# A change to a kernel

A Trainium2 kernel in raw Bass. Each change is traced through the code before it is run; then its result is given, and at the end why.

## The inputs

From the reference program:

~~~python
D_MODEL = 1024
BATCH = 1
SEQ = 256
DEPTH = 1
DEC_BATCH = 8
DEC_SEQ = 4
PAST_LEN = 2048
PAGE_SIZE = 128
D_MIX = D_MODEL
SSD_WIDTH = D_MIX // 2
SSD_HEAD_DIM = 64
SSD_HEADS = SSD_WIDTH // SSD_HEAD_DIM
SSD_GROUPS = 2
HEADS_PER_GROUP = SSD_HEADS // SSD_GROUPS
D_STATE = 128
CONV_W = 4
CONV_DIM = SSD_WIDTH + 2 * SSD_GROUPS * D_STATE
SSD_CHUNK = 128
MLP_WIDTH = D_MIX - SSD_WIDTH
MLP_HEADS = 8
MLP_HEAD_DIM = MLP_WIDTH // MLP_HEADS
MLP_CHUNK = 128
IN_DIM = SSD_WIDTH + CONV_DIM + SSD_HEADS + 2 * MLP_WIDTH
N_EXPERTS = 32
TOP_K = 4
D_FF = D_MODEL
SWIGLU_LIMIT = 7.0
SWIGLU_ALPHA = 1.702
MOE_BLOCK = 128
PLE_DIM = 256
EPS = 1e-6
kernel_name = "hymba_ssd_chunkmlp_moe_step"
~~~

The reference program's inputs, by name, type and shape:

~~~text
x_prompt: float32 [1, 256, 1024]
x_sample: float32 [8, 4, 1024]
state_ssm: float32 [1, 8, 8, 64, 128]
state_conv: float32 [1, 8, 3, 1024]
p_prompt: float32 [1, 1, 256, 256]
p_sample: float32 [1, 8, 4, 256]
norm_mix_g: float32 [1, 1024]
w_in: float32 [1, 1024, 2568]
conv_w: float32 [1, 4, 1024]
conv_b: float32 [1, 1024]
dt_bias: float32 [1, 8]
a_log: float32 [1, 8]
d_skip: float32 [1, 8]
ssd_norm_g: float32 [1, 512]
v_norm_g: float32 [1, 512]
v_norm_b: float32 [1, 512]
w_spatial: float32 [1, 8, 128, 128]
b_spatial: float32 [1, 8, 128]
mlp_out_g: float32 [1, 512]
w_out: float32 [1, 1024, 1024]
norm_moe_g: float32 [1, 1024]
w_router: float32 [1, 1024, 32]
b_router: float32 [1, 32]
w_up: float32 [1, 32, 1024, 2048]
b_up: float32 [1, 32, 2048]
w_down: float32 [1, 32, 1024, 1024]
b_down: float32 [1, 32, 1024]
norm_ple_g: float32 [1, 1024]
w_ple_gate: float32 [1, 1024, 1024]
w_ple_proj: float32 [1, 256, 1024]
norm_final_g: float32 [1024]
~~~

## The kernel

This version passes the check below. Parts that the changes do not touch are left out, as marked.

~~~python
from contextlib import ExitStack
import concourse.bass as bass
from concourse import mybir
ALU = mybir.AluOpType
ACT = mybir.ActivationFunctionType
AX_X = mybir.AxisListType.X
F32 = mybir.dt.float32
BF16 = mybir.dt.bfloat16
I32 = mybir.dt.int32
P = 128
D = 1024
KD = D // P
T_PROMPT, B_S, L_S = 256, 8, 4
T_S = B_S * L_S
T = T_PROMPT + T_S
ROWS = [128, 128, T_S]
TOK = [slice(0, 128), slice(128, 256), slice(256, T)]
NCH = 3
ORDER = (2, 0, 1)
SSD, HEADS, HD, GROUPS, HPG, N_ST = 512, 8, 64, 2, 4, 128
CONV = 1024
MLP, MHEADS, MHD = 512, 8, 64
NE, TOPK, FF = 32, 4, 1024
# ... lines 24 to 27 left out
LIMIT, ALPHA, EPS = 7.0, 1.702, 1e-6
NEG = -1e30
# ... lines 30 to 42 stand in the diff
    jobs += [("yos", 4, 6), (("z", 1), 1, 1)]
    jobs += [(("h0T", b), 1, (2, 3, 4, 5)) for b in range(B_S)]
    jobs += [(("st", c), 1, (7, 0)) for c in range(2)]
# ... lines 46 to 53 left out
    turned = lambda c: [(("mT", c, 0), 1, more), (("mT", c, 1), 1, more)]
# ... lines 55 to 59 left out
    for name, reads, bank in jobs:
# ... lines 61 to 63 left out
        if not isinstance(bank, int):
            banks = bank or tuple(range(8))
            turn[banks] = turn.get(banks, -1) + 1
            bank = banks[turn[banks] % len(banks)]
# ... lines 68 to 71 left out
def build(nc, I, O):
    PS = plan_psum()
    ctx = ExitStack()
    with ctx:
        def sb(name, shape, dt=F32):
            return ctx.enter_context(nc.sbuf_tensor(name, shape, dt))
        def semaphores(text):
            return {n: ctx.enter_context(nc.semaphore(n)) for n in text.split()}
        ring = sb("ring", [P, 12 * 2048])
        h = sb("h", [P, NCH, D])
        aT = sb("aT", [P, KD, T])
        arena = sb("arena", [P, 21504])
        ident, upper, strict, ones, negm = (sb(n, [P, P]) for n in ("ident", "upper", "strict", "ones", "negm"))
# ... lines 85 to 89 left out
        pf = sb("pf", [P, KD, 9])
        gmoe = sb("gmoe", [P, KD])
        pb = sb("pb", [P, 3 * HEADS])
        brow = sb("brow", [P, NE])
        wrt = sb("wrt", [P, KD, NE])
# ... lines 95 to 100 left out
        bsp = sb("bsp", [P, MHEADS])
        bss = sb("bss", [T_S, MHEADS])
        decs = sb("decs", [P, 4, B_S])
        npf = sb("npf", [1, 8])
        npi = sb("npi", [1, 1], I32)
        dtr, dta, dtb, dtc, dt, av, acum, atot, eac, dec = (
# ... lines 107 to 109 left out
        ss_x, rs_x, ss_m, rs_m, ss_o, rs_o, ss_p, rs_p, ss_f, rs_f, rs_v, ss_f2 = (stat[:, n, :] for n in range(12))
        ss_g, rs_g = gstat[:, 0, :], gstat[:, 1, :]
        def view(at, *dims):
            n = 1
            for x in dims:
                n *= x
            v = arena[:, at:at + n]
            names = "abcd"[:len(dims)]
            return v.rearrange("p (%s) -> p %s" % (" ".join(names), " ".join(names)),
                               **dict(zip(names, dims))) if len(dims) > 1 else v
# ... lines 120 to 126 stand in the diff
        bmask = view(12288, B_S, N_ST)
        xd2, sel8, seq4 = view(11008, P), view(11136, HEADS), view(11144, B_S)
# ... lines 129 to 131 left out
        xp = xall[:, :, 0:T_PROMPT + 3]
        xps = xall[:, :, T_PROMPT + 3:].rearrange("p k (s b) -> p k s b", b=B_S)
        hs1, hs2 = view(14848, SSD), view(15360, SSD)
        wsp = view(14848, MHEADS, P)
        h0t = view(4864, 4, SSD)
        prow = view(15872, 1024)
# ... lines 138 to 143 left out
        dtT, bd, yoff2 = view(19456, T), view(19456, SSD), view(19456, SSD)
# ... lines 145 to 148 left out
        bsn = view(11008, P)
        lmat = [view(3840, HEADS, P), view(15872, HEADS, P)]
        lmat_s = view(19200, HEADS, T_S)[0:T_S]
        idle_rows = view(19200, 256).bitcast(BF16)
# ... lines 153 to 164 left out
        xT = aT_flat[:, 0:1024].rearrange("p (x k s) -> p x k s", x=2, k=KD)
# ... lines 166 to 183 left out
        w_xbc = ring[:, 0:8192].rearrange("p (k n) -> p k n", k=KD)
# ... lines 185 to 200 left out
        bank = [ctx.enter_context(nc.psum_tensor(f"bank{b}", [P, 512], F32)) for b in range(8)]
        bup_split = nc.dram_tensor("bup_split", [3, NE, 2 * FF + D], BF16, kind="Internal").ap()
        bank_full = [ctx.enter_context(nc.semaphore(f"bank_full{b}")) for b in range(8)]
        bank_free = [ctx.enter_context(nc.semaphore(f"bank_free{b}")) for b in range(8)]
# ... lines 205 to 215 stand in the diff
        w_full = [ctx.enter_context(nc.semaphore(f"w_full{s}")) for s in range(N_BUFS)]
        s_full = [ctx.enter_context(nc.semaphore(f"s_full{s}")) for s in range(2)]
# ... lines 218 to 222 left out
        def filled(eng, name):
            b, full, _, _ = PS[name]
            eng.wait_ge(bank_full[b], full)
            return bank[b]
        def stored(eng, name):
            b, _, _, after = PS[name]
            eng.wait_ge(bank_free[b], after)
# ... lines 230 to 236 left out
        def freed(name):
            return bank_free[PS[name][0]]
# ... lines 239 to 241 left out
        N_CONST = 9
        CV_ROWS = T_S + (L_S + 3) * B_S
        CH = [(c, hf) for c in range(NCH) for hf in range(2)]
        hs3 = lambda ap: ap.rearrange("p (h d) -> p h d", d=HD)
        def over(ap, shape):
            return ap.unsqueeze(2).to_broadcast(shape)
        block = ctx.enter_context(nc.Block())
        @block.sync
        def _(sp):
            xr = I["x_prompt"].rearrange("a (c p) d -> p (a c) d", p=P)
# ... lines 252 to 264 stand in the diff
            sp.dma_start(w_zuv[0], w_in[:, :, 0:SSD]).then_inc(S["z_in"], 16)
            bu = I["b_up"][0].rearrange("e (q n) -> (e q) n", n=512)
            sp.dma_start(bup_f[:, 0:512], bu).then_inc(S["bup_in"], 16)
            sp.dma_start(bup_f[:, 512:768], I["b_down"][0].rearrange("e (q n) -> (e q) n", n=256)).then_inc(S["bup_in"], 16)
            sp.dma_start(w_zuv[1], w_in[:, :, o + HEADS:o + HEADS + MLP]).then_inc(S["u_in"], 16)
            sp.dma_start(w_zuv[2], w_in[:, :, o + HEADS + MLP:o + HEADS + 2 * MLP]).then_inc(S["v_in"], 16)
            sp.dma_start(vgb[:, 0, :], I["v_norm_g"][0].partition_broadcast(P)).then_inc(S["vgb_in"], 16)
            sp.dma_start(vgb[:, 1, :], I["v_norm_b"][0].partition_broadcast(P)).then_inc(S["vgb_in"], 16)
            sp.dma_start(wrt[:, :, :], I["w_router"][0].rearrange("(k p) n -> p k n", p=P)).then_inc(S["wrt_in"], 16)
# ... lines 274 to 276 left out
            sp.dma_start(h0, I["state_ssm"][0].rearrange("b h q n -> b (h q) n").rearrange("b (t p) n -> p b t n", p=P))\
              .then_inc(S["h0_in"], 16)
# ... lines 279 to 343 left out
            for n, c in enumerate(ORDER):
                for hf in range(2):
                    half = slice(512 * hf, 512 * hf + 512)
                    sp.wait_ge(S["yo_ok"], 2 * n + hf + 1)
                    if c < 2:
                        sp.dma_start(ypr[:, c, half], yout[:, c, half]).then_inc(S["y_out"], 16)
                    else:
                        sp.dma_start(O["y_sample"].rearrange("b s d -> (b s) d")[:, half], yout[0:T_S, 2, half])\
                          .then_inc(S["y_out"], 16)
            sp.wait_ge(S["y_out"], 32 * NCH)
        @block.gpsimd
        def _(pool):
            n_done = [0]
            def step(ins):
# ... lines 358 to 366 stand in the diff
            pool.memset(xp[:, :, 0:3], 0.0).then_inc(S["pads"], 1)
            step(pool.memset(ones[:, :], 1.0))
            pool.affine_select(out=upper[:, :], in_=ones[:, :], compare_op=ALU.is_ge, fill=0.0,
                               base=0, pattern=[[1, P]], channel_multiplier=-1).then_inc(S["consts"], 1)
            pool.affine_select(out=strict[:, :], in_=ones[:, :], compare_op=ALU.is_ge, fill=0.0,
                               base=-1, pattern=[[1, P]], channel_multiplier=-1).then_inc(S["consts"], 1)
            step(pool.memset(negm[:, :], 0.0))
            pool.affine_select(out=negm[:, :], in_=negm[:, :], compare_op=ALU.is_ge, fill=NEG,
                               base=0, pattern=[[1, P]], channel_multiplier=-1).then_inc(S["consts"], 1)
# ... lines 376 to 383 left out
            pool.tensor_scalar(negm_s[:, :], upper_s[:, :], -1.0, -NEG, ALU.add, ALU.mult).then_inc(S["consts"], 1)
            step(pool.affine_select(out=seq_s[:, :], in_=ones[0:T_S, 0:B_S], compare_op=ALU.is_ge, fill=0.0, base=0,
                                    pattern=[[-L_S, B_S]], channel_multiplier=1))
            pool.affine_select(out=seq_s[:, :], in_=seq_s[:, :], compare_op=ALU.is_ge, fill=0.0, base=L_S - 1,
                               pattern=[[L_S, B_S]], channel_multiplier=-1).then_inc(S["consts"], 1)
            step(pool.memset(rep4[:, :], 0.0))
            r4 = rep4[:, :].rearrange("p (b s) -> p b s", b=B_S)
            pool.affine_select(out=r4, in_=r4, compare_op=ALU.not_equal, fill=1.0, base=0,
                               pattern=[[0, B_S], [1, L_S]], channel_multiplier=-1).then_inc(S["consts"], 1)
            pool.iota(iota[:, :], pattern=[[1, CAP]], base=0, channel_multiplier=0,
                      allow_small_or_imprecise_dtypes=True).then_inc(S["consts"], 1)
            pool.iota(thr[:, :], pattern=[[CAP, PASSES - 1]], base=CAP, channel_multiplier=0,
                      allow_small_or_imprecise_dtypes=True).then_inc(S["consts"], 1)
            one_m = ones[:, 0:T_S].unsqueeze(1).to_broadcast([P, B_S, T_S])
            step(pool.affine_select(out=seqm, in_=one_m, compare_op=ALU.is_ge, fill=0.0, base=0,
# ... lines 399 to 404 stand in the diff
            pool.wait_ge(S["bup_in"], 32)
            step(pool.tensor_copy(bup_p[:, 0, :], bup_f))
# ... lines 407 to 428 left out
            pool.dma_start(O["new_ssm_prompt"][0, 0].rearrange("h q n -> (h q) n").rearrange("(t p) n -> p t n", p=P),
                           xdt[:, 0, :].rearrange("p (t n) -> p t n", t=4)).then_inc(S["hf_out"], 16)
# ... lines 431 to 435 left out
            pool.dma_start(w_pp, I["w_ple_proj"][0].rearrange("(k p) n -> p k n", p=P)).then_inc(S["pr_in"], 16)
            pool.dma_start(prows[:, 0:2, :], I["p_prompt"][0].rearrange("a (c p) d -> p (a c) d", p=P))\
# ... lines 438 to 444 stand in the diff
                r = slice(NE * t, NE * t + NE)
                pool.tensor_copy(one_hot[r, 0:PASSES * NE].rearrange("p (n e) -> p n e", n=PASSES),
                                 ident[r, r].unsqueeze(1).to_broadcast([NE, PASSES, NE])).then_inc(S["oh_tab"], 1)
# ... lines 448 to 453 left out
            def row_rstd(n):
# ... lines 455 to 457 left out
                pool.wait_ge(S["hss"], n + 1)
# ... lines 459 to 473 left out
            pool.wait_ge(S["hf_out"], 16)
            pool.wait_ge(S["ns_out"], 16)
            pool.wait_ge(S["v_out"], 16)
            pool.wait_ge(S["hf_out"], 16)
            pool.wait_ge(S["ns_out"], 16)
        @block.tensor
        def _(pe):
            def open_bank(name):
                b, _, before, _ = PS[name]
                if before:
                    pe.wait_ge(bank_free[b], before)
                return bank[b]
            def close_bank(name, mm):
                mm.then_inc(bank_full[PS[name][0]], 1)
            def keep_clock(n, b, rows):
# ... lines 489 to 501 stand in the diff
                    k = k0 + j
                    mm = pe.transpose(o[:, j * ROWS[c]:(j + 1) * ROWS[c]], src[0:ROWS[c], c, k * P:(k + 1) * P],
                                      ident[0:ROWS[c], 0:ROWS[c]])
                close_bank(name, mm)
            def rows_product(tag, c, w, ks=range(KD), first=True, last=True, src=aT, halves=(0, 1), split=False):
                for hf in ((None,) if c == 2 else halves):
# ... lines 508 to 510 left out
                    for k in ks:
                        start, stop = first and k - ks[0] < sums, last and ks[-1] - k < sums
                        for f in ((0, 1) if c == 2 else (hf,)):
                            at = T_S * (2 * (k % sums) + f)
                            out = o[at:at + T_S, :] if c == 2 else o[:, :]
                            mm = pe.matmul(out, src[:, k, TOK[c]], w[:, k, 512 * f:512 * f + 512], start=start, stop=stop)
# ... lines 517 to 557 stand in the diff
            for c in range(2):
# ... lines 559 to 572 left out
            close_bank("acb2", mm)
            pe.wait_ge(S["aex_ok"], 1)
            o = open_bank("decs")
# ... lines 576 to 598 stand in the diff
            pe.matmul(o[0:T_S, 0:32], rep4[:, :], wspT[0:L_S, :, 0:L_S], start=True, stop=True)
            mm = pe.matmul(o[0:T_S, 32:40], rep4[:, :], bsp[0:L_S, :], start=True, stop=True)
            close_bank("rep", mm)
# ... lines 602 to 834 left out
            pe.sem_inc(S["y_full"], 1)
# ... lines 836 to 952 left out
        def _(act):
            n_done = [0]
            def step(ins):
# ... lines 956 to 1009 stand in the diff
            act.activation(edec, atot[:, 1, :], ACT.Exp).then_inc(S["eac_ok"], 1)
# ... lines 1011 to 1015 left out
            stored(act, "acb2")
            act.activation(lmat_s, lmat_s, ACT.Exp).then_inc(S["lexp"], 1)
            def conv_silu(ts):
# ... lines 1019 to 1032 stand in the diff
            for c in range(NCH):
                r = slice(0, ROWS[c])
                o = filled(act, ("xtm", c))
                act.activation(xs[r, c, :], o[r, :], ACT.Copy).then_inc(freed(("xtm", c)), 1)
# ... lines 1037 to 1040 left out
                else:
                    for t in range(4):
                        g = t // 2
                        act.activation(b4[T_S * t:T_S * t + T_S, :], o[r, N_ST * g:N_ST * g + N_ST], ACT.Copy)\
# ... lines 1045 to 1058 stand in the diff
                for g in range(GROUPS):
                    squares(junk[r, 0:256], xs[r, c, 256 * g:256 * g + 256], ss_g[r, 2 * c + g:2 * c + g + 1],
                            "ygs", 2 * c + g)
# ... lines 1062 to 1067 stand in the diff
            y_squares(2)
            gelu("v", 0, vs)
            gelu("v", 1, vs)
            o = filled(act, "hf")
            act.activation(xdt[:, 0, :], o[:, :], ACT.Copy).then_inc(freed("hf"), 1)
            gelu("u", 0, us)
            gelu("u", 1, us)
            act.wait_ge(S["ygs"], 6)
# ... lines 1076 to 1089 left out
            def part(n, k):
                c = ORDER[n]
                r = slice(0, ROWS[c])
                if k == 0:
                    act.wait_ge(S["rso_ok"], n + 1)
                    act.activation(mbs[r, :] if c == 2 else mbf[:, c, 0, :], h[r, c, :], ACT.Copy,
                                   scale=rs_o[r, c:c + 1]).then_inc(S["m1_ok"], 1)
# ... lines 1097 to 1129 left out
            def expert(q, x):
                i, m, odd = BODY * q + x, 2 * q + x // 2, x % 2
                act.wait_ge(S["act_ready"], 2 * i + 1)
                for n in range(2):
                    act.wait_ge(S["g_ready"], 2 * i + 1 + n)
                    act.activation(sq[:, 256 * n:256 * n + 256], sg[:, 256 * n:256 * n + 256], ACT.Sigmoid,
                                   scale=ALPHA).then_inc(S["sig_ready"], 1)
# ... lines 1137 to 1190 left out
        def _(dve):
            n_done = [0]
            def put(ins):
                n_done[0] += 1
                ins.then_inc(S["vch"], 1)
                return n_done[0]
            def after(n):
                dve.wait_ge(S["vch"], n)
            def step(ins):
                after(put(ins))
            tt, ts, stt = dve.tensor_tensor, dve.tensor_scalar, dve.scalar_tensor_tensor
            def rstd(out, sums, total, sem=None):
                w = out.shape[-1]
                v, t = nwt[:, 0, 0:w], nwt[:, 1, 0:w]
                step(ts(v, sums, 1.0 / total, EPS, ALU.mult, ALU.add))
                step(ts(out.bitcast(I32), v.bitcast(I32), -0.5, float(0x5f3759df), ALU.mult, ALU.add))
                if w == 1:
                    step(ts(v, v, -0.5, None, ALU.mult))
                for n in range(3):
                    if w == 1:
                        step(stt(t, out, v, out, ALU.mult, ALU.mult))
                    else:
                        step(stt(t, out, -0.5, out, ALU.mult, ALU.mult))
                        step(tt(t, t, v, ALU.mult))
                    last = stt(out, t, 1.5, out, ALU.add, ALU.mult)
                    if sem and n == 2:
                        last.then_inc(S[sem], 1)
                    else:
                        step(last)
            dve.memset(idle_rows, 0.0).then_inc(S["idle_ok"], 1)
            step(dve.memset(stat[:, :, :], 0.0))
            step(dve.memset(gstat[:, :, :], 0.0))
            step(dve.memset(mv[:, :, :], 0.0))
            dve.memset(small[:, :, :], 0.0).then_inc(S["vinit"], 1)
# ... lines 1225 to 1249 stand in the diff
                def tap(n, j):
                    return xp[:, t, j:j + T_PROMPT] if n == 0 else xps[:, t, j:j + L_S, :]
                last = [put(ts(outs[n], tap(n, 0), pf[:, t, 0:1], pf[:, t, 4:5], ALU.mult, ALU.add)) for n in range(2)]
                for j in range(1, 4):
                    for n in range(2):
                        after(last[n])
                        ins = stt(outs[n], tap(n, j), pf[:, t, j:j + 1], outs[n], ALU.mult, ALU.add)
                        if j == 3:
# ... lines 1258 to 1268 stand in the diff
            dve.wait_ge(S["pads"], 1)
            convolve(0)
            dve.wait_ge(S["dtexp"], 1)
            ts(dtc, dtb, 1.0, None, ALU.add).then_inc(S["dtadd"], 1)
            dve.wait_ge(S["dtadd"], 1)
            step(ts(dta, dtc, -1.0, None, ALU.add))
            dve.wait_ge(S["dtln"], 1)
            step(ts(dtc, dta, 0.0, None, ALU.is_equal))
            step(tt(dta, dta, dtc, ALU.add))
            step(tt(av, av, dtc, ALU.add))
            step(dve.reciprocal(dta, dta))
            step(tt(dta, dta, av, ALU.mult))
            step(tt(dta, dta, dtb, ALU.mult))
            step(stt(dt, dtr, 0.0, dta, ALU.max, ALU.add))
            dve.wait_ge(S["anexp"], 1)
            stt(av, dt, -1.0, aneg.unsqueeze(1).to_broadcast([P, NCH, HEADS]), ALU.mult, ALU.mult).then_inc(S["a_ok"], 1)
            dve.wait_ge(S["a_ok"], 1)
            dve.tensor_copy(hs3(aex[0:T_S, :]), over(av[0:T_S, 2, :], [T_S, HEADS, HD])).then_inc(S["aex_ok"], 1)
# ... lines 1287 to 1292 stand in the diff
            dve.tensor_copy(small[0:T_S, 6:8, 16:24], o[0:T_S, 16:32].rearrange("p (a h) -> p a h", a=2))\
               .then_inc(freed("acum"), 1)
            stored(dve, "acum")
            dve.wait_ge(S["sel8_ok"], 1)
            o = filled(dve, "acT")
            tt(bd.rearrange("p (j i) -> p j i", j=HPG), o[:, 0:P].unsqueeze(1).to_broadcast([P, HPG, P]),
               over(sel8[:, 0:HPG], [P, HPG, P]), ALU.mult).then_inc(freed("acT"), 1)
            o = filled(dve, "acb2")
            for hh in range(HEADS):
# ... lines 1302 to 1308 stand in the diff
                    rows = o[:, :].rearrange("p (h i) -> p h i", h=HPG)
                    dve.tensor_copy(atot[:, c, 4 * g:4 * g + 4], rows[:, :, P - 1]).then_inc(freed(("acb", c, g)), 1)
                    for j in range(HPG):
                        hh = HPG * g + j
                        stt(lmat[c][:, hh, :], rows[:, j, :], acum[:, c, hh:hh + 1], negm[:, :],
                            ALU.subtract, ALU.add).then_inc(freed(("acb", c, g)), 1)
            for c in range(2):
# ... lines 1316 to 1324 stand in the diff
            tt(wsps[0:T_S, :, :, :], for_b, block_s[:, :].rearrange("p (b s) -> p b s", b=B_S).unsqueeze(1)
               .to_broadcast([T_S, MHEADS, B_S, L_S]), ALU.mult).then_inc(freed("rep"), 1)
            dve.tensor_copy(bss[:, :], o[0:T_S, 32:40]).then_inc(freed("rep"), 1)
            dve.wait_ge(S["xact_ok"], 8)
# ... lines 1329 to 1404 left out
            def v_stats(c):
                r = slice(0, ROWS[c])
                stored(dve, ("v", c) if c < 2 else "zuv2")
                return put(dve.bn_stats(bn[r, c, :], vs[r, c, :]))
# ... lines 1409 to 1414 stand in the diff
            new_states(1)
            dve.wait_ge(S["ygs"], 6)
            rstd(rs_g, ss_g, 256)
            for c in ORDER:
                r = slice(0, ROWS[c])
                for g in range(GROUPS):
                    ts(xs[r, c, 256 * g:256 * g + 256], xs[r, c, 256 * g:256 * g + 256],
                       rs_g[r, 2 * c + g:2 * c + g + 1], None, ALU.mult).then_inc(S["yn_ok"], 1)
# ... lines 1423 to 1433 left out
            for c in ORDER:
                r = slice(0, ROWS[c])
                n = put(tt(vs[r, c, :], vs[r, c, :], vgb[r, 0, :], ALU.mult))
            after(n)
# ... lines 1438 to 1444 stand in the diff
                tt(us[r, c, :], us[r, c, :], zs[r, c, :], ALU.mult).then_inc(S["mix_ok"], 1)
            dve.wait_ge(S["y_ok"], 3)
            o = filled(dve, ("sp", 2))
            tt(hs3(zs[0:T_S, 2, :]), hs3(o[0:T_S, :]), over(bss[:, :], [T_S, MHEADS, MHD]), ALU.add).then_inc(freed(("sp", 2)), 1)
# ... lines 1449 to 1460 left out
            for n, c in enumerate(ORDER):
                r = slice(0, ROWS[c])
# ... lines 1463 to 1469 stand in the diff
            def residual(n, halves=(0, 1)):
                c = ORDER[n]
                r = slice(0, ROWS[c])
                for m in range(2 if c == 2 else 1):
                    for hf in halves:
# ... lines 1475 to 1477 left out
                        if m:
                            dve.wait_ge(freed(job), PS[job][2] + 1 + hf)
# ... lines 1480 to 1617 left out
            def expert(q, x, add_before):
# ... lines 1619 to 1639 left out
                dve.tensor_copy(ysb[CAP * odd:CAP * odd + CAP, 512:1024], bank[4][CAP:2 * CAP, :]).then_inc(S["ysb_ok"], 1)
# ... lines 1641 to 1646 left out
            for c, hf, b in ((0, 0, PP_BANK[1]), (1, 0, PP_BANK[3]), (1, 1, PP_BANK[4])):
                dve.tensor_copy(pp[:, c, 512 * hf:512 * hf + 512], bank[b][:, :]).then_inc(S["pp_free"], 1)
# ... lines 1649 to 1653 left out
            add_pair(n_pass * (NE // 2) - 1)
# ... lines 1655 to 1661 stand in the diff
            dve.wait_ge(S["rs_p_ok"], 1)
            rstd(rs_p[:, 0:2], ss_p[:, 0:2], D, "rs_p_ok")
            def gated(n):
                c = ORDER[n]
                r = slice(0, ROWS[c])
                for hf in range(2):
# ... lines 1668 to 1673 left out
                    tt(h[r, c, half], h[r, c, half], pgs[r, c, half], ALU.add).then_inc(S["hfin"], 1)
# ... lines 1675 to 1708 left out
def kernel(**inputs):
# ... lines 1710 to 1714 left out
    for name in _INS:
        a = _np.ascontiguousarray(inputs[name])
        arrays[f"in_{name}_dram"] = a
        ins[name] = nc.dram_tensor(f"in_{name}_dram", a.shape, mybir.dt.from_np(a.dtype), kind="ExternalInput").ap()
# ... lines 1719 to 1723 left out
~~~

## The check

Each version is built for the chip and then run in the instruction-level simulator with its race detector on. The run must end, and the outputs must be finite and agree with the reference within bounds. A version can fail by a data race, a semaphore race, a deadlock, NaN or inf, wrong values, a read of memory that it has not written, or a refusal by the build. The simulator fills memory that was never written with NaN and refuses most reads of bytes that still belong to an earlier tile.

## Change 1, to the kernel above

~~~diff
--- before.py
+++ after.py
@@ -30,13 +30,13 @@
 BIG = 3e38
 def plan_psum():
     both = [(c, hf) for c in range(NCH) for hf in range(2)]
-    jobs = [("par", 2, None)]
+    jobs = [("gx", 1, None)]
     jobs += [(("xT", *ch), 1, None) for ch in both]
-    jobs += [("dtT", 1, None), (("xbc", 0), 2, None), ("dt", 3, None), (("xbc", 1), 2, None), (("xbc", 2), 2, None)]
-    jobs += [("acum", 2, None), ("acT", 1, None), ("acb2", 8, None), ("decs", 1, None), (("xbc", 3), 2, None)]
+    jobs += [(("xbc", t), 2, None) for t in range(4)] + [("rsb", 1, None), ("dtT", 1, None), ("par", 2, None), ("dt", 3, None)]
+    jobs += [(("wT", q), 1, None) for q in range(2)] + [("bT", 1, None)]
+    jobs += [("acum", 2, None), ("acT", 1, None), ("acb2", 8, None), ("decs", 1, None), (("xbc", 4), 2, None)]
     jobs += [(("acb", c, g), 5, None) for c in range(2) for g in range(GROUPS)]
-    jobs += [(("wT", q), 1, None) for q in range(2)] + [("bT", 1, None)]
-    jobs += [(("xbc", t), 2, None) for t in range(4, 8)] + [("rep", 2, None), (("z", 0), 1, None)]
+    jobs += [(("xbc", t), 2, None) for t in range(5, 8)] + [("rep", 2, None), (("z", 0), 1, None)]
     jobs += [(("cv", hf), 1, None) for hf in range(2)]
     jobs += [(("cb", c), 2, None) for c in range(NCH)]
     jobs += [((n, c), 4 if (n, c) == ("btm", 2) else 1, None) for c in range(NCH) for n in ("xtm", "btm")]
@@ -120,7 +120,7 @@
         xact = view(0, KD, T)
         zs, us, vs = view(2304, NCH, SSD), view(3840, NCH, MLP), view(5376, NCH, MLP)
         xs, xdt = view(6912, NCH, SSD), view(8448, NCH, SSD)
-        xn = view(6912, NCH, D)
+        rdiag, rsb = view(6912, NCH, P), view(7296, T)
         xdtd = view(9984, NCH, SSD)
         junk_x = view(9984, 1024)
         btm = view(11520, NCH, 2, N_ST)
@@ -205,11 +205,11 @@
         S = semaphores(
             "a_ok ach act_ready bias_in oh_ok oh_tab aex_ok anexp a0_free a0_full a1_free a1_full bmask_ok brow_in bs_in bup_in "
             "bup_parts bup_stored cmask_ok consts conv_ok cv_out dec_in dt dt_in sel8_ok dtabs dtadd dtexp dtln "
-            "eac_ok end_moe fin_ss fss g_ok g_ready gex gf_in gl_ok h0_in h0t_used hf_out hfin hss ident_ok idle_ok "
+            "eac_ok end_moe fin_ss fss g_ok g_ready gex gf_in gl_ok g_in rdiag_ok rs_ok zuv_ok h0_in h0t_used hf_out hfin hss ident_ok idle_ok "
             "lexp m1_ok m2_ok m3_ok m_ok mask_ok mix_done mix_ok moe_done mss ngm_ok npass_ok "
             "ns_out pads par_in pb_in pch pg_sig pg_sum pp_free pp_full pr_in pt_free pt_full r1_ok rs_p_ok rso_ok sel0_ok sel_ok sig_ready sumsq tables "
             "u_in up_free up_full v_in v_out vch vgb_in vinit vn_ok w_used wmask wo_half wo_in wrt_in wrt_ok wsp_in "
-            "gm_in xact_ok xdtd_ok xn_ok xt_full xt_ready y_full y_ok y_out ygs yn_ok yo_ok ysb_ok z_in")
+            "gm_in xact_ok xdtd_ok xt_full xt_ready y_full y_ok y_out ygs yn_ok yo_ok ysb_ok z_in")
         xbc_in = [ctx.enter_context(nc.semaphore(f"xbc_in{q}")) for q in range(4)]
         x_in = [ctx.enter_context(nc.semaphore(f"x_in{c}")) for c in range(NCH)]
         pw_in = [ctx.enter_context(nc.semaphore(f"pw_in{q}")) for q in range(2)]
@@ -252,13 +252,12 @@
             sp.dma_start(h[:, 0, :], xr[:, 0, :]).then_inc(x_in[0], 16)
             sp.dma_start(h[:, 1, :], xr[:, 1, :]).then_inc(x_in[1], 16)
             sp.dma_start(h[0:T_S, 2, :], I["x_sample"].rearrange("b s d -> (b s) d")).then_inc(x_in[2], 16)
-            sp.wait_ge(S["par_in"], 16 * 8)
             w_in = I["w_in"][0].rearrange("(k p) n -> p k n", p=P)
             o = SSD + CONV
+            for q in range(4):
+                sp.dma_start(w_xbc[:, 2 * q:2 * q + 2, :], w_in[:, 2 * q:2 * q + 2, SSD:o]).then_inc(xbc_in[q], 16)
             with nc.allow_non_contiguous_dma(reason="eight dt columns"):
                 sp.dma_start(w_dt, w_in[:, :, o:o + HEADS]).then_inc(S["dt_in"], 16)
-            for q in range(4):
-                sp.dma_start(w_xbc[:, 2 * q:2 * q + 2, :], w_in[:, 2 * q:2 * q + 2, SSD:o]).then_inc(xbc_in[q], 16)
             sp.dma_start(wsp, I["w_spatial"][0].rearrange("h i j -> i h j")).then_inc(S["wsp_in"], 16)
             sp.dma_start(bsn[0:MHEADS, :], I["b_spatial"][0]).then_inc(S["bs_in"], 16)
             sp.dma_start(brow[:, :], I["b_router"][0].partition_broadcast(P)).then_inc(S["brow_in"], 16)
@@ -358,9 +357,6 @@
                 n_done[0] += 1
                 ins.then_inc(S["pch"], 1)
                 pool.wait_ge(S["pch"], n_done[0])
-            pool.dma_start(pb[:, 0:HEADS], I["dt_bias"][0].partition_broadcast(P)).then_inc(S["pb_in"], 16)
-            pool.dma_start(pb[:, HEADS:2 * HEADS], I["a_log"][0].partition_broadcast(P)).then_inc(S["pb_in"], 16)
-            pool.dma_start(pb[:, 2 * HEADS:], I["d_skip"][0].partition_broadcast(P)).then_inc(S["pb_in"], 16)
             step(pool.memset(ident[:, :], 0.0))
             pool.affine_select(out=ident[:, :], in_=ident[:, :], compare_op=ALU.not_equal, fill=1.0,
                                base=0, pattern=[[-1, P]], channel_multiplier=1).then_inc(S["ident_ok"], 1)
@@ -399,6 +395,14 @@
                                     pattern=[[-L_S, B_S], [1, T_S]], channel_multiplier=0))
             pool.affine_select(out=seqm, in_=seqm, compare_op=ALU.is_ge, fill=0.0, base=L_S - 1,
                                pattern=[[L_S, B_S], [-1, T_S]], channel_multiplier=0).then_inc(S["consts"], 1)
+            for c in range(NCH):
+                pool.wait_ge(x_in[c], 16)
+            pool.dma_start(pb[:, 0:HEADS], I["dt_bias"][0].partition_broadcast(P)).then_inc(S["pb_in"], 16)
+            pool.dma_start(pb[:, HEADS:2 * HEADS], I["a_log"][0].partition_broadcast(P)).then_inc(S["pb_in"], 16)
+            pool.dma_start(pb[:, 2 * HEADS:], I["d_skip"][0].partition_broadcast(P)).then_inc(S["pb_in"], 16)
+            with nc.allow_non_contiguous_dma(reason="pairs of gains"):
+                pool.dma_start(gmoe[:, :].rearrange("p (j a) -> p j a", a=2),
+                               I["norm_moe_g"][0].rearrange("(j p a) -> p j a", p=P, a=2)).then_inc(S["gm_in"], 16)
             pool.wait_ge(S["wsp_in"], 16)
             pool.affine_select(out=wsp, in_=wsp, compare_op=ALU.is_ge, fill=0.0, base=0,
                                pattern=[[0, MHEADS], [-1, P]], channel_multiplier=1).then_inc(S["wmask"], 1)
@@ -438,7 +442,7 @@
                 .then_inc(S["pr_in"], 16)
             pool.dma_start(prows[0:T_S, 2, :], I["p_sample"][0].rearrange("b s d -> (b s) d")).then_inc(S["pr_in"], 16)
             pool.wait_ge(S["wrt_in"], 16)
-            pool.tensor_tensor(wrt[:, :, :], wrt[:, :, :], over(pf[:, :, 7], [P, KD, NE]), ALU.mult).then_inc(S["wrt_ok"], 1)
+            pool.tensor_tensor(wrt[:, :, :], wrt[:, :, :], over(pf[:, :, 6], [P, KD, NE]), ALU.mult).then_inc(S["wrt_ok"], 1)
             pool.wait_ge(S["mix_done"], 1)
             step(pool.memset(one_hot[:, :], 0.0))
             for t in range(3):
@@ -489,13 +493,13 @@
                 for _ in range(n):
                     pe.matmul(bank[b][:, :], rows[:, 0:P], rows[:, 0:512], start=True, stop=True)
             pe.wait_ge(S["idle_ok"], 1)
-            keep_clock(24, 7, idle_rows)
+            keep_clock(12, 7, idle_rows)
             pe.wait_ge(S["ident_ok"], 1)
-            pe.wait_ge(S["par_in"], 16 * 8)
-            o = open_bank("par")
+            pe.wait_ge(S["g_in"], 16)
+            o = open_bank("gx")
             for k in range(KD):
-                mm = pe.transpose(o[:, 33 * k:33 * k + 33], prow[0:33, k * P:(k + 1) * P], ident[0:33, 0:33])
-            close_bank("par", mm)
+                mm = pe.transpose(o[:, k:k + 1], prow[0:1, k * P:(k + 1) * P], ident[0:1, 0:1])
+            close_bank("gx", mm)
             def transposed(name, src, c, k0=0):
                 o = open_bank(name)
                 for j in range(4):
@@ -517,41 +521,63 @@
                     if last:
                         close_bank(name, mm)
                 return mm
-            keep_clock(10, 7, idle_rows)
             for c in range(NCH):
-                pe.wait_ge(S["xn_ok"], c + 1)
+                pe.wait_ge(x_in[c], 16)
                 for hf in range(2):
-                    transposed(("xT", c, hf), xn, c, 4 * hf)
+                    transposed(("xT", c, hf), h, c, 4 * hf)
                     keep_clock(2, 7, idle_rows)
-            for c in range(NCH):
-                for hf in range(2):
-                    stored(pe, ("xT", c, hf))
-            pe.wait_ge(S["dt_in"], 16)
             def cleared(name):
                 o = open_bank(name)
                 pe.matmul(o[:, :], idle_rows[:, 0:P], idle_rows[:, 0:512], start=True, stop=True)
                 return o
+            def project_xbc(ts, ks=range(KD)):
+                for t in ts:
+                    o = open_bank(("xbc", t)) if ks[0] == 0 else bank[PS[("xbc", t)][0]]
+                    for k in ks:
+                        pe.wait_ge(xbc_in[k // 2], 16)
+                        mm = pe.matmul(o[:, 0:T], w_xbc[:, k, t * P:(t + 1) * P], aT[:, k, :],
+                                       start=(k == 0), stop=(k == KD - 1))
+                    if ks[-1] == KD - 1:
+                        close_bank(("xbc", t), mm)
+            for c in range(NCH):
+                for hf in range(2):
+                    stored(pe, ("xT", c, hf))
+            project_xbc(range(4), range(0, 2))
+            project_xbc(range(4), range(2, 4))
+            pe.wait_ge(S["consts"], N_CONST)
+            pe.wait_ge(S["rdiag_ok"], NCH)
+            o = open_bank("rsb")
+            for c in range(NCH):
+                mm = pe.matmul(o[:, TOK[c]], ones[0:ROWS[c], :], rdiag[0:ROWS[c], c, 0:ROWS[c]], start=True, stop=True)
+            close_bank("rsb", mm)
+            pe.wait_ge(S["dt_in"], 16)
             o = cleared("dtT")
             for k in range(KD):
                 at = T_S * (k % 4)
                 mm = pe.matmul(o[at:at + HEADS, 0:T], w_dt[:, k, :], aT[:, k, :], start=(k < 4), stop=(k >= 4))
             close_bank("dtT", mm)
-            def project_xbc(ts):
-                for t in ts:
-                    o = open_bank(("xbc", t))
-                    for k in range(KD):
-                        pe.wait_ge(xbc_in[k // 2], 16)
-                        mm = pe.matmul(o[:, 0:T], w_xbc[:, k, t * P:(t + 1) * P], aT[:, k, :],
-                                       start=(k == 0), stop=(k == KD - 1))
-                    close_bank(("xbc", t), mm)
-            project_xbc((0,))
+            pe.wait_ge(S["par_in"], 16 * 7)
+            o = open_bank("par")
+            for k in range(KD):
+                mm = pe.transpose(o[:, 33 * k:33 * k + 33], prow[0:33, k * P:(k + 1) * P], ident[0:33, 0:33])
+            close_bank("par", mm)
+            project_xbc((0,), range(4, 8))
             pe.wait_ge(S["sel8_ok"], 1)
             stored(pe, "dtT")
             o = open_bank("dt")
             for c in range(NCH):
                 mm = pe.matmul(o[0:ROWS[c], 8 * c:8 * c + 8], dtT[:, TOK[c]], sel8, start=True, stop=True)
             close_bank("dt", mm)
-            project_xbc((1, 2))
+            project_xbc((1, 2, 3), range(4, 8))
+            pe.wait_ge(S["wmask"], 1)
+            for q in range(2):
+                o = open_bank(("wT", q))
+                for j in range(4):
+                    mm = pe.transpose(o[:, j * P:(j + 1) * P], wsp[:, 4 * q + j, :], ident[:, :])
+                close_bank(("wT", q), mm)
+            pe.wait_ge(S["bs_in"], 16)
+            o = open_bank("bT")
+            close_bank("bT", pe.transpose(o[:, 0:MHEADS], bsn[0:MHEADS, :], ident[0:MHEADS, 0:MHEADS]))
             pe.wait_ge(S["consts"], N_CONST)
             pe.wait_ge(S["a_ok"], 1)
             o = open_bank("acum")
@@ -576,23 +602,14 @@
             for t in range(4):
                 mm = pe.matmul(o[:, 8 * t:8 * t + 8], aex[0:T_S, t * P:(t + 1) * P], seq_s[:, :], start=True, stop=True)
             close_bank("decs", mm)
-            project_xbc((3,))
+            project_xbc((4,))
             stored(pe, "acT")
             outs = [open_bank(("acb", q // GROUPS, q % GROUPS)) for q in range(4)]
             for q in range(4):
                 r = slice(T_S * q, T_S * q + T_S)
                 mm = pe.matmul(outs[q][:, :], ones[r, :], bd[r, :], start=True, stop=True)
                 close_bank(("acb", q // GROUPS, q % GROUPS), mm)
-            pe.wait_ge(S["wmask"], 1)
-            for q in range(2):
-                o = open_bank(("wT", q))
-                for j in range(4):
-                    mm = pe.transpose(o[:, j * P:(j + 1) * P], wsp[:, 4 * q + j, :], ident[:, :])
-                close_bank(("wT", q), mm)
-            pe.wait_ge(S["bs_in"], 16)
-            o = open_bank("bT")
-            close_bank("bT", pe.transpose(o[:, 0:MHEADS], bsn[0:MHEADS, :], ident[0:MHEADS, 0:MHEADS]))
-            project_xbc(range(4, 8))
+            project_xbc(range(5, 8))
             for n in (("wT", 0), ("wT", 1), "bT"):
                 stored(pe, n)
             o = open_bank("rep")
@@ -956,54 +973,44 @@
                 n_done[0] += 1
                 ins.then_inc(S["ach"], 1)
                 act.wait_ge(S["ach"], n_done[0])
-            act.dma_start(prow[0:24, :], I["state_conv"][0].rearrange("b k n -> (b k) n")).then_inc(S["par_in"], 16)
-            act.dma_start(prow[24:28, :], I["conv_w"][0]).then_inc(S["par_in"], 16)
-            act.dma_start(prow[28:29, :], I["conv_b"]).then_inc(S["par_in"], 16)
-            act.dma_start(prow[29:30, :], I["norm_mix_g"]).then_inc(S["par_in"], 16)
+            act.dma_start(prow[0:1, :], I["norm_mix_g"]).then_inc(S["g_in"], 16)
+            act.dma_start(prow[1:25, :], I["state_conv"][0].rearrange("b k n -> (b k) n")).then_inc(S["par_in"], 16)
+            act.dma_start(prow[25:29, :], I["conv_w"][0]).then_inc(S["par_in"], 16)
+            act.dma_start(prow[29:30, :], I["conv_b"]).then_inc(S["par_in"], 16)
             act.dma_start(prow[30:31, 0:SSD], I["ssd_norm_g"]).then_inc(S["par_in"], 16)
             act.dma_start(prow[30:31, SSD:D], I["mlp_out_g"]).then_inc(S["par_in"], 16)
             act.dma_start(prow[31:32, :], I["norm_moe_g"]).then_inc(S["par_in"], 16)
             act.dma_start(prow[32:33, :], I["norm_ple_g"]).then_inc(S["par_in"], 16)
-            with nc.allow_non_contiguous_dma(reason="pairs of gains"):
-                act.dma_start(gmoe[:, :].rearrange("p (j a) -> p j a", a=2),
-                              I["norm_moe_g"][0].rearrange("(j p a) -> p j a", p=P, a=2)).then_inc(S["gm_in"], 16)
             def squares(scratch, src, sums, sem, n):
                 if n:
                     act.wait_ge(S[sem], n)
                 act.activation(scratch, src, ACT.Square, accum_out=sums).then_inc(S[sem], 1)
             act.wait_ge(S["vinit"], 1)
-            act.wait_ge(x_in[0], 16)
-            squares(junk_x, h[:, 0, :], ss_x[:, 0:1], "sumsq", 0)
-            act.wait_ge(x_in[2], 16)
-            squares(junk_x[0:T_S, :], h[0:T_S, 2, :], ss_x[0:T_S, 2:3], "sumsq", 1)
+            for c in range(NCH):
+                r = slice(0, ROWS[c])
+                act.wait_ge(x_in[c], 16)
+                squares(junk_x[r, :], h[r, c, :], ss_x[r, c:c + 1], "sumsq", c)
+            o = filled(act, "rsb")
+            act.activation(rsb, o[:, 0:T], ACT.Copy).then_inc(freed("rsb"), 1)
+            o = filled(act, "dtT")
+            act.activation(dtT, o[:, 0:T], ACT.Copy).then_inc(freed("dtT"), 1)
             o = filled(act, "par")
             act.wait_ge(freed("par"), 1)
             act.activation(xps[:, :, 0:3, :],
-                           o[:, 0:33 * KD].rearrange("p (k n) -> p k n", k=KD)[:, :, 0:24]
+                           o[:, 0:33 * KD].rearrange("p (k n) -> p k n", k=KD)[:, :, 1:25]
                            .rearrange("p k (b j) -> p k j b", b=B_S), ACT.Copy).then_inc(freed("par"), 1)
-            def store_xbc(t):
-                o = filled(act, ("xbc", t))
-                act.activation(xp[:, t, 3:T_PROMPT + 3], o[:, 0:T_PROMPT], ACT.Copy).then_inc(freed(("xbc", t)), 1)
-                act.activation(xps[:, t, 3:, :], o[:, T_PROMPT:T].rearrange("p (b s) -> p s b", b=B_S), ACT.Copy)\
-                   .then_inc(freed(("xbc", t)), 1)
-            o = filled(act, "dtT")
-            act.activation(dtT, o[:, 0:T], ACT.Copy).then_inc(freed("dtT"), 1)
-            store_xbc(0)
             act.wait_ge(S["dtabs"], 1)
             act.activation(dtb, dta, ACT.Exp, scale=-1.0).then_inc(S["dtexp"], 1)
             act.wait_ge(S["dtadd"], 1)
             act.activation(av, dtc, ACT.Ln).then_inc(S["dtln"], 1)
             act.wait_ge(S["pb_in"], 48)
             act.activation(aneg, pb[:, HEADS:2 * HEADS], ACT.Exp).then_inc(S["anexp"], 1)
-            store_xbc(1)
-            store_xbc(2)
-            o = filled(act, "decs")
-            act.activation(decs[:, :, :].rearrange("p t b -> p (t b)"), o[:, 0:32], ACT.Exp).then_inc(freed("decs"), 1)
-            store_xbc(3)
             for q in range(2):
                 o = filled(act, ("wT", q))
                 act.activation(wspT[:, 4 * q:4 * q + 4, :].rearrange("p h i -> p (h i)"), o[:, :], ACT.Copy)\
                    .then_inc(freed(("wT", q)), 1)
+            o = filled(act, "decs")
+            act.activation(decs[:, :, :].rearrange("p t b -> p (t b)"), o[:, 0:32], ACT.Exp).then_inc(freed("decs"), 1)
             act.wait_ge(S["dec_in"], 1)
             act.activation(eac, acum, ACT.Exp).then_inc(S["eac_ok"], 1)
             act.activation(dec, dec, ACT.Exp).then_inc(S["eac_ok"], 1)
@@ -1019,14 +1026,10 @@
                 for t in ts:
                     act.wait_ge(S["conv_ok"], 2 * t + 2)
                     act.activation(xact[:, t, :], xact[:, t, :], ACT.Silu).then_inc(S["xact_ok"], 1)
-            store_xbc(4)
-            conv_silu(range(4))
-            for t in range(5, 8):
-                store_xbc(t)
-                conv_silu((t - 1,))
-            conv_silu((7,))
+            conv_silu(range(8))
+            act.wait_ge(S["rs_ok"], 1)
             o = filled(act, ("z", 0))
-            act.activation(zs[:, 0, :], o[:, :], ACT.Silu).then_inc(freed(("z", 0)), 1)
+            act.activation(zs[:, 0, :], o[:, :], ACT.Silu, scale=rs_x[:, 0:1]).then_inc(freed(("z", 0)), 1)
             for hf in range(2):
                 o = filled(act, ("cv", hf))
                 act.activation(cv[0:CV_ROWS, 512 * hf:512 * hf + 512], o[0:CV_ROWS, :], ACT.Copy).then_inc(freed(("cv", hf)), 1)
@@ -1045,14 +1048,14 @@
                            .then_inc(freed(("btm", c)), 1)
             def gelu(name, c, dst):
                 o = filled(act, (name, c))
-                act.activation(dst[:, c, :], o[:, :], ACT.Gelu_apprx_tanh).then_inc(freed((name, c)), 1)
+                act.activation(dst[:, c, :], o[:, :], ACT.Gelu_apprx_tanh, scale=rs_x[:, c:c + 1]).then_inc(freed((name, c)), 1)
             for b in range(B_S):
                 if b >= 4:
                     act.wait_ge(S["h0t_used"], (b - 4) // 2 + 1)
                 o = filled(act, ("h0T", b))
                 act.activation(h0t[:, b % 4, :], o[:, :], ACT.Copy).then_inc(freed(("h0T", b)), 1)
             o = filled(act, ("z", 1))
-            act.activation(zs[:, 1, :], o[:, :], ACT.Silu).then_inc(freed(("z", 1)), 1)
+            act.activation(zs[:, 1, :], o[:, :], ACT.Silu, scale=rs_x[:, 1:2]).then_inc(freed(("z", 1)), 1)
             def y_squares(c):
                 r = slice(0, ROWS[c])
                 act.wait_ge(S["y_ok"], c + 1)
@@ -1062,6 +1065,7 @@
             act.wait_ge(S["cv_out"], 16 * L_S)
             y_squares(0)
             y_squares(1)
+            act.wait_ge(S["zuv_ok"], 1)
             o = filled(act, "zuv2")
             for n, (dst, f) in enumerate(((zs, ACT.Silu), (us, ACT.Gelu_apprx_tanh), (vs, ACT.Gelu_apprx_tanh))):
                 act.activation(dst[0:T_S, 2, :], o[T_S * n:T_S * n + T_S, :], f).then_inc(freed("zuv2"), 1)
@@ -1225,25 +1229,33 @@
             dve.wait_ge(S["ident_ok"], 1)
             dve.tensor_reduce(sel8, ident[:, :].rearrange("p (q r) -> p r q", q=4)[:, 0:HEADS, :], AX_X, ALU.add)\
                 .then_inc(S["sel8_ok"], 1)
-            dve.wait_ge(S["vinit"], 1)
-            dve.wait_ge(x_in[1], 16)
-            step(dve.tensor_tensor_reduce(view(0, D), h[:, 1, :], h[:, 1, :], 1.0, 0.0, ALU.mult, ALU.add, ss_x[:, 1:2]))
-            dve.wait_ge(S["sumsq"], 2)
-            rstd(rs_x, ss_x, D)
-            for c in range(NCH):
-                r = slice(0, ROWS[c])
-                ts(xn[r, c, :], h[r, c, :], rs_x[r, c:c + 1], None, ALU.mult).then_inc(S["xn_ok"], 1)
-            o = filled(dve, "par")
-            dve.tensor_copy(pf[:, :, :], o[:, 0:33 * KD].rearrange("p (k n) -> p k n", k=KD)[:, :, 24:33])\
-               .then_inc(freed("par"), 1)
-            dve.wait_ge(freed("par"), 1)
+            o = filled(dve, "gx")
+            dve.tensor_copy(pf[:, :, 8], o[:, 0:KD]).then_inc(freed("gx"), 1)
+            dve.wait_ge(freed("gx"), 1)
             def turned(tag, g, order):
                 for c, hf in order:
                     o = filled(dve, (tag, c, hf))
                     n = ROWS[c]
                     tt(aT[:, 4 * hf:4 * hf + 4, TOK[c]], o[:, 0:4 * n].rearrange("p (k t) -> p k t", k=4),
                        over(pf[:, 4 * hf:4 * hf + 4, g], [P, 4, n]), ALU.mult).then_inc(freed((tag, c, hf)), 1)
-            turned("xT", 5, CH)
+            turned("xT", 8, CH)
+            dve.wait_ge(S["vinit"], 1)
+            dve.wait_ge(S["sumsq"], 3)
+            rstd(rs_x, ss_x, D, "rs_ok")
+            dve.wait_ge(S["rs_ok"], 1)
+            for c in range(NCH):
+                r = slice(0, ROWS[c])
+                ts(rdiag[r, c, 0:ROWS[c]], ident[r, 0:ROWS[c]], rs_x[r, c:c + 1], None, ALU.mult).then_inc(S["rdiag_ok"], 1)
+            for n in range(1, 3):
+                n_rep = put(dve.tensor_copy(rs_x[T_S * n:T_S * n + T_S, 2:3], rs_x[0:T_S, 2:3]))
+            o = filled(dve, "par")
+            dve.tensor_copy(pf[:, :, 0:8], o[:, 0:33 * KD].rearrange("p (k n) -> p k n", k=KD)[:, :, 25:33])\
+               .then_inc(freed("par"), 1)
+            def scale_xbc(t):
+                o = filled(dve, ("xbc", t))
+                tt(xp[:, t, 3:T_PROMPT + 3], o[:, 0:T_PROMPT], rsb[:, 0:T_PROMPT], ALU.mult).then_inc(freed(("xbc", t)), 1)
+                tt(xps[:, t, 3:, :], o[:, T_PROMPT:T].rearrange("p (b s) -> p s b", b=B_S),
+                   rsb[:, T_PROMPT:].rearrange("p (b s) -> p s b", b=B_S), ALU.mult).then_inc(freed(("xbc", t)), 1)
             def convolve(t):
                 stored(dve, ("xbc", t))
                 outs = (xact[:, t, 0:T_PROMPT], xact[:, t, T_PROMPT:].rearrange("p (b s) -> p s b", b=B_S))
@@ -1258,11 +1270,14 @@
                             ins.then_inc(S["conv_ok"], 1)
                         else:
                             last[n] = put(ins)
+            stored(dve, "rsb")
+            scale_xbc(0)
             dve.wait_ge(S["pb_in"], 48)
             o = filled(dve, "dt")
             for c in range(NCH):
                 r = slice(0, ROWS[c])
-                tt(dtr[r, c, :], o[r, 8 * c:8 * c + 8], pb[r, 0:HEADS], ALU.add).then_inc(freed("dt"), 1)
+                stt(dtr[r, c, :], o[r, 8 * c:8 * c + 8], rs_x[r, c:c + 1], pb[r, 0:HEADS], ALU.mult, ALU.add)\
+                    .then_inc(freed("dt"), 1)
             stored(dve, "dt")
             stt(dta, dtr, -1.0, dtr, ALU.mult, ALU.max).then_inc(S["dtabs"], 1)
             stored(dve, "par")
@@ -1287,6 +1302,10 @@
             dve.wait_ge(S["consts"], N_CONST)
             for t in range(4):
                 n_seq = put(dve.tensor_copy(seq4[T_S * t:T_S * t + T_S, :], seq_s[:, :]))
+            for t in range(1, 4):
+                scale_xbc(t)
+            o = filled(dve, "bT")
+            dve.tensor_copy(bsp[:, :], o[:, 0:MHEADS]).then_inc(freed("bT"), 1)
             convolve(1)
             o = filled(dve, "acum")
             dve.tensor_copy(acum[:, 0:2, :].rearrange("p c h -> p (c h)"), o[:, 0:16]).then_inc(freed("acum"), 1)
@@ -1302,7 +1321,6 @@
                 stt(lmat_s[:, hh, :], o[0:T_S, hh * T_S:(hh + 1) * T_S], acum[0:T_S, 2, hh:hh + 1], negm_s[:, :],
                     ALU.subtract, ALU.add).then_inc(freed("acb2"), 1)
             convolve(2)
-            convolve(3)
             for c in range(2):
                 for g in range(GROUPS):
                     o = filled(dve, ("acb", c, g))
@@ -1316,9 +1334,9 @@
                 for g in range(GROUPS):
                     stored(dve, ("acb", c, g))
             tt(dec, atot, acum, ALU.subtract).then_inc(S["dec_in"], 1)
-            o = filled(dve, "bT")
-            dve.tensor_copy(bsp[:, :], o[:, 0:MHEADS]).then_inc(freed("bT"), 1)
+            convolve(3)
             for t in range(4, 8):
+                scale_xbc(t)
                 convolve(t)
             o = filled(dve, "rep")
             for_b = o[0:T_S, 0:32].rearrange("p (h i) -> p h i", h=MHEADS).unsqueeze(2).to_broadcast([T_S, MHEADS, B_S, L_S])
@@ -1409,6 +1427,10 @@
             dve.wait_ge(S["h0_in"], 16)
             stored(dve, "decs")
             new_states(0)
+            after(n_rep)
+            o = filled(dve, "zuv2")
+            three = slice(0, 3 * T_S)
+            ts(o[three, :], o[three, :], rs_x[three, 2:3], None, ALU.mult).then_inc(S["zuv_ok"], 1)
             gated_y(2)
             v_stats(2)
             v_stats(0)
@@ -1438,7 +1460,7 @@
             for c in ORDER:
                 r = slice(0, ROWS[c])
                 tt(vs[r, c, :], vs[r, c, :], vgb[r, 1, :], ALU.add).then_inc(S["vn_ok"], 1)
-            turned("cat", 6, [(c, 0) for c in ORDER])
+            turned("cat", 5, [(c, 0) for c in ORDER])
             def mixed(c):
                 r = slice(0, ROWS[c])
                 stored(dve, ("u", c) if c < 2 else "zuv2")
@@ -1463,7 +1485,7 @@
                 dve.wait_ge(S["mss"], n + 1)
                 rstd(rs_m[:, c:c + 1], ss_m[:, c:c + 1], MLP)
                 ts(us[r, c, :], us[r, c, :], rs_m[r, c:c + 1], None, ALU.mult).then_inc(S["m_ok"], 1)
-            turned("cat", 6, [(c, 1) for c in ORDER])
+            turned("cat", 5, [(c, 1) for c in ORDER])
             for c in ORDER:
                 stored(dve, ("cat", c, 1))
             dve.memset(npf[0:1, 7:8], 0.0).then_inc(S["mix_done"], 1)
@@ -1655,7 +1677,7 @@
             for j in range(2):
                 dve.wait_ge(s_free[j], n_pass * (NE // 2 * S_READS[j]) + S_BASE)
             dve.memset(npf[0:1, 7:8], 0.0).then_inc(S["moe_done"], 1)
-            turned("nT", 8, [(c, hf) for c in ORDER for hf in range(2)])
+            turned("nT", 7, [(c, hf) for c in ORDER for hf in range(2)])
             dve.wait_ge(S["fss"], 1)
             rstd(rs_p[:, 2:3], ss_p[:, 2:3], D, "rs_p_ok")
             dve.wait_ge(S["fss"], 3)
~~~

### Trace

1. Hunks in order.
- plan_psum: new jobs "gx" and "rsb"; "par", wT, bT and xbc reordered.
- arena: `xn` becomes `rdiag` [6912,7296) and `rsb` [7296,7584).
- Semaphores: g_in, rdiag_ok, rs_ok, zuv_ok added; xn_ok removed.
- sp: the par_in wait is dropped; w_xbc loads come before w_dt.
- pool: pb and gmoe DMAs move behind the x_in waits; wrt scale uses pf column 6.
- pe: "gx" transposes of `prow[0:1]`; xT from `h`; xbc 0..3 split over k; "rsb" matmuls; "par", wT and bT moved.
- act: prow rows renumbered; three squares; rsb and dtT copies; store_xbc removed; `scale=rs_x`; zuv_ok wait.
- dve: gx copy to `pf[:, :, 8]`; rstd, rdiag, rs_x replicas; scale_xbc; dt scaled; zuv2 scaled in PSUM; `turned` columns 8, 5, 5, 7.

2. Bank rotation over range(8). gx 0; xT 1..6; xbc0 7, xbc1 0, xbc2 1, xbc3 2; rsb 3; dtT 4; par 5; dt 6; wT0 7, wT1 0; bT 1; acum 2; acT 3; acb2 4; decs 5; xbc4 6; acb 7, 0, 1, 2; xbc5 3, xbc6 4, xbc7 5; rep 6; z0 7.

3. Split accumulation. xbc0..3 stay open on banks 7, 0, 1, 2 from k=0 to k=7. The writes in between (rsb, dtT, par, dt) go to 3, 4, 5, 6, so no `start=True` clears their bits. `keep_clock(2, 7, ...)` ends before xbc0 opens bank 7. The next users of 7, 0, 1, 2 open after `close_bank` and the free waits. xbc0 gets k 0-1, 2-3, 4-7, and xbc1..3 the same, closing when `ks[-1] == 7`.

4. Does prow get loaded under another reader? Row 0 is read for gx after `g_in` 16. "par" reads rows 0:33 after `par_in` 112, which is the seven DMAs printed. Row map: 0 mix gain, 1:25 state, 25:29 conv_w, 29 conv_b, 30 ssd/mlp gain, 31 moe gain, 32 ple gain. pf[0:8] takes columns 25:33, so 0..3 are taps, 4 bias, 5 cat, 6 moe, 7 ple. The edits 6→5, 7→6 and 8→7 match, and column 8 comes from gx. Further uses of pf columns would be in lines left out.

5. gx transposes: `o[:, k:k+1]` fp32, [1,128] in, identity [1,1]. Each is a 4-byte column at its own address and nothing accumulates. The dve waits `freed("gx")` 1 before `turned` reads pf column 8; gx is the first job on bank 0, so the count 1 is right.

6. The raw waits `act.wait_ge(freed("par"), 1)`. In the old plan par was the first job on bank 0, so value 1 meant the dve copy out of par was complete. Now par is on bank 5, whose earlier job is ("xT", 2, 0) with 1 read: the order is xT(0,0) 1, (0,1) 2, (1,0) 3, (1,1) 4, (2,0) 5, (2,1) 6. So `bank_free[5]` reaches 1 when the dve finishes xT(2,0), before par is opened (`before` = 1). The act wait at value 1 is therefore already met when par is full, and it no longer orders the act after the dve.

7. Following step 6. The act sequence is filled rsb, copy; filled dtT, copy; `filled(act, "par")`; the empty wait; activation reading bank 5 columns 1:25 of each k, all 128 partitions. The dve sequence is rdiag, the replicas, `filled(dve, "par")`, then `tensor_copy` reading bank 5 columns 25:33. Both wait on `bank_full[5]` at the same value. No act wait between lies behind the dve copy: rsb needs only rdiag_ok, which precedes it. The dve copy waits on nothing from the act's par read, since `stored(dve, "rsb")` comes later and concerns bank 3. The Trainium skill, PSUM — Partial Sum Buffer, states that a ScalarE read with a VectorE read on one bank and quadrant collides even at disjoint columns. The old wait existed to keep these two apart. The two reads are unordered, which is a PSUM bank conflict. Both engines are idle just then: the dve has waited since rdiag, and the act's dtT copy ends around the time the eight par transposes finish.

8. Semaphore side of the same place: both readers increment `bank_free[5]`, to 3 in total. The next opener, decs, waits for 3, which needs both increments. The wait at 1 is met by the xT increment alone, which precedes par's fill through the pe. No ambiguous wait arises, so the fault is the unordered access.

9. rsb and rdiag. The dve writes rdiag from ident after `rs_ok`; the pe waits `rdiag_ok` 3 and `consts`. Output column t is sum over rows of ones × diag, giving rs[t] on every partition. Chunk 2 uses 32 rows and rdiag[0:32, 2, 0:32], all written. The dve reads rsb after `stored(dve, "rsb")`. `xs` overlays rsb; the act writes xs after `conv_silu(range(8))`, which waits conv_ok 16, after scale_xbc(7) was stored. Ordered.

10. rs_x. Sums come from three squares after vinit; the dve waits sumsq 3. The replicas write rows 32:96 of column 2 after `rs_ok`, with `put`. The next `step` waits vch past them, and `after(n_rep)` guards zuv2. The dt `stt` reads rs_x[0:32, 2], outside the written rows. The act reads rs_x after `rs_ok` 1.

11. Deadlock check. The pe's wT0 on bank 7 needs scale_xbc(0), which needs rsb copied; met. wT1 on bank 0 needs scale_xbc(1), which the dve reaches after a_ok; that chain needs dt from the pe, already issued, and the act's Exp and Ln, which come before its wT copies. bT and acum need xbc2 and xbc3 freed, in the same loop. xbc4 on bank 6 needs dt freed. acb needs wT, bT and acum freed, all earlier than the dve's acb reads. rep on bank 6 needs scale_xbc(4), which comes before `filled(dve, "rep")`. No cycle appears among the printed lines.

12. zuv2: the dve scales rows 0:96 in place in fp32 PSUM, with one PSUM tensor input; the act waits `zuv_ok`. Its bank plan is in lines left out. xps rows 0:3 and 3: are disjoint, and `stored(dve, "par")` precedes convolve(0). The pool's read of pf column 6 follows lines left out.

13. Weighing. Accumulation, column numbers and waits elsewhere close on printed lines. The one open fault is step 7: the unchanged constant 1 in `act.wait_ge(freed("par"), 1)` is met by an earlier job on bank 5, leaving the act and dve reads of bank 5 unordered on every schedule. The forecast is a PSUM bank conflict reported by the race detector, with a pass only if read-against-read on a bank goes unflagged.

Verdict before the run: it fails with a data race (chance of passing: 22 in 100).

### Result

The version failed with a data race.

~~~text
PsumBankConflict: PSUM bank conflict (core 0): Activation READ(bank5) and the earlier DVE READ(bank5) both use PSUM bank 5, partitions 0-31, and nothing orders them: the earlier instruction is DVE instruction #30 and engine Activation is only synchronized with DVE instructions through #27.
Prior Instruction I-4270 : DVE TensorCopy wait:S[bank_full5]>=2 out=[dt.float32@pf_set:[[72, 128], [9, 8], [1, 8]]] in=[dt.float32@bank5_set+25:[[512, 128], [33, 8], [1, 8]]]  update:S[bank_free5]++1
Current Instruction I-3694 : ACT Activation wait:S[bank_free5]>=1 out=[dt.float32@arena_set+12547:[[21504, 128], [315, 8], [1, 24]]] in=[dt.float32@bank5_set+1:[[512, 128], [33, 8], [1, 3], [3, 8]], 0, 1, 0] func=ActivationFunctionType.Copy  update:S[bank_free5]++1
~~~

## Trying a fix

Steps 6 and 7 found this fault. The Activation read I-3694 waits only `S[bank_free5]>=1`, which ("xT", 2, 0) already met; the DVE copy I-4270 raises it to 2. The repair must count from par's own opening value, `PS["par"][2]`.

~~~diff
--- before.py
+++ after.py
@@ -996,5 +996,5 @@
             act.activation(dtT, o[:, 0:T], ACT.Copy).then_inc(freed("dtT"), 1)
             o = filled(act, "par")
-            act.wait_ge(freed("par"), 1)
+            act.wait_ge(freed("par"), PS["par"][2] + 1)
             act.activation(xps[:, :, 0:3, :],
                            o[:, 0:33 * KD].rearrange("p (k n) -> p k n", k=KD)[:, :, 1:25]
~~~

The wait becomes 2, reached only when the DVE copy out of par has finished, so the two reads of bank 5 are ordered. The DVE needs nothing from the Activation par read before that copy, so no cycle arises, and the total of 3 for decs stays. `freed("gx")` at 1 is right, since gx is first on bank 0. The remaining risk is a later fault that this stop hid, likely around zuv2 or the left-out lines; a pass is more likely than not. Chance of passing: 75 in 100.

The patched version passed the check.

The pass confirms that the conflict on bank 5 is gone and that nothing behind it stops the run; the patched version was not run on a chip. The patch cures the fault: the act's copy out of "par" now starts after the dve's. It gives up only the overlap of those two reads, which the bank forbids, and no part of the change.

## Why change 1 failed

In the kernel before the change, "par" was the first job on its bank, so a count of 1 could come only from the dve copy; the literal was right by position alone. The Trainium skill, PSUM — Partial Sum Buffer, gives the deciding rule: two engines that access one bank and quadrant at the same time collide, reads included. On a chip the page gives status 1004 and mostly wrong read data when the reads overlap.

The trace in hindsight. Steps 6 and 7 decided it and hold. The run settles the doubt of step 13: a read against a read on one bank is flagged. Steps 4 and 12 rested on left-out lines (other uses of pf columns, the zuv2 bank, the pool's read of column 6), and the timing remark ending step 7 was a guess. The trace named no second fault; the patched version leaves those places as they were and passes in the simulator.

To carry over. When the job list of a PSUM bank plan is reordered, recount every wait on `bank_free` that carries a literal value: an earlier job on the same bank may already meet it, which can leave the accesses of two engines to one bank unordered, reads included.
